# A change to a kernel

A Trainium2 kernel in Tile. Each change is traced through the code before it is run; then its result is given, and at the end why.

## The inputs

From the reference program:

~~~python
D_MODEL = 1024
BATCH = 1
SEQ = 512
DEPTH = 1
CHUNK = 64
QBLK = 128
A_QBLK = CHUNK
HEAD_DIM = 64
A_HEADS = 8
A_DIM = A_HEADS * HEAD_DIM
IDX_HEADS = 8
IDX_DIM = 64
TOPK_MAX = 256
B_HEADS = 8
B_DIM = B_HEADS * HEAD_DIM
C_HEADS = 4
C_HEAD_DIM = 128
C_DIM = C_HEADS * C_HEAD_DIM
N_MEM = 256
N_BRANCH = 3
D_FF = ((8 * D_MODEL // 3 + 255) // 256) * 256
REL_BUCKETS = 32
REL_MAX_DIST = 128
EPS = 1e-6
SPLIT_SIZES = (A_DIM, A_DIM, A_DIM, IDX_HEADS * IDX_DIM, IDX_DIM, IDX_HEADS,
               B_DIM, B_DIM, B_DIM, C_DIM, N_BRANCH * D_MODEL)
N_IN = sum(SPLIT_SIZES)
DEPTH_2 = 2
N_A = DEPTH_2 // 2
N_B = DEPTH_2 - N_A
PLE_DIM = 256
ROPE_THETA = 10000.0
A_HEADS_2 = 4
A_DQK = 128
A_DV = 256
A_QK = A_HEADS_2 * A_DQK
A_VW = A_HEADS_2 * A_DV
A_CONV = 4
A_CHUNK = 64
A_COLS = 2 * A_QK + 3 * A_VW + 2 * A_HEADS_2
B_KV_HEADS = 4
B_HD = 128
DILATED_GROUPS = ((128, 1), (512, 4), (2048, 16))
B_GROUPS = len(DILATED_GROUPS)
B_QW = B_GROUPS * B_KV_HEADS * B_HD
def setup_inputs(seed=0):
    out = dict(first_inputs(seed))
    for name, value in second_inputs(seed + 1).items():
        if name != "x":
            out[name + "_2"] = value
    return out
def setup_inputs(seed=0):
    import zlib
    import numpy as np
    out = dict(_drawn_inputs(seed))
    spreads = {}
    factors = {'b_gate': 8.0,
     'g_mem': 8.0,
     'g_mix_post': 3.319,
     'g_ffn_pre': 3.147,
     'g_ffn_post': 4.719,
     'hnorm_a_2': 3.598,
     'norm_kv_2': 8.0,
     'knorm_2': 8.0,
     'norm_b_2': 8.0,
     'qnorm_b_2': 8.0,
     'ple_norm_2': 7.307}
    for name, (base, spread) in spreads.items():
        noise = np.random.default_rng([zlib.crc32(name.encode()), seed]).standard_normal(out[name].shape)
        drawn = base * np.exp(spread * noise) if base else spread * noise
        out[name] = __import__('jax').numpy.asarray(drawn.astype(out[name].dtype))
    for name, factor in factors.items():
        out[name] = (out[name] * factor).astype(out[name].dtype)
    return out
~~~

## The kernel

This version passes the check below. Parts that the changes do not touch are left out, as marked.

~~~python
import math
from contextlib import ExitStack
import numpy as np
import concourse.bass as bass
import concourse.tile as tile
from concourse import mybir
from concourse import bass_isa
F32 = mybir.dt.float32
F32R = mybir.dt.float32r
BF = mybir.dt.bfloat16
AF = mybir.ActivationFunctionType
OP = mybir.AluOpType
PSUM = bass.MemoryType.PSUM
RMAX = bass_isa.ReduceOp.max
T = 512
# ... lines 16 to 28 left out
NV = _o
# ... lines 30 to 35 left out
def constants():
    p = np.arange(128)[:, None]
    c = np.arange(128)[None, :]
    m = {
        "ident": (p == c), "ones": np.ones((128, 128)),
        "stickneg": np.where(p >= c, NEG, 0.0),
        "chunkneg": np.where((c // 64) > (p // 64), NEG, 0.0),
        "causneg": np.where(p > c, NEG, 0.0),
    }
# ... lines 45 to 53 stand in the diff
    d3 = np.where((c - p >= 0) & ((c - p) % 4 == 0), 0.0, NEG)
    late = np.concatenate([cos2, sin2, d1, d2, d3], axis=1)
    return np.ascontiguousarray(cst, np.float32), np.ascontiguousarray(late, np.float32)
def rel_bucket(rel):
    nb, max_exact = 16, 8
    n = np.abs(rel)
    large = max_exact + (np.log(np.maximum(n, 1).astype(np.float32) / np.float32(max_exact))
# ... lines 61 to 68 left out
class K:
    def __init__(s, ctx, tc, A, dbg=None):
        s.ctx, s.tc, s.nc, s.A = ctx, tc, tc.nc, A
# ... lines 72 to 74 left out
        s.ready, s.share, s.pool_share, s.hi_dve = {}, 0.0, 0.0, False
        s.b4 = None
    def pool(s, name, bufs=1, space=None, ctx=None):
        kw = {"space": space} if space is not None else {}
        return (ctx or s.ctx).enter_context(s.tc.tile_pool(name=name, bufs=bufs, **kw))
# ... lines 80 to 92 left out
    def act(s, out, in_, func, **kw):
        i = s.nc.scalar.activation(out, in_, func, **kw)
        s.after(i, s.fence)
        s.since.append(i)
    def mm(s, out, l, r, start=False, stop=False):
        s.nc.tensor.matmul(out, l, r, start=start, stop=stop, skip_group_check=True)
    def mm3(s, out, l, r, start=False, stop=False):
        s.mm(out, l[0], r[0], start=start)
        s.mm(out, l[0], r[1])
        s.mm(out, l[1], r[0], stop=stop)
    def pre(s, *spec):
        nc = s.nc
        u = len(s.order)
        s.order.append(spec)
        raw = s.wraw.tile([128, 1024], F32, name="wraw")
        for c in ((0, 512), (512, 1024)) if u == 0 else ((0, 1024),):
            nc.sync.dma_start(raw[:, c[0]:c[1]], s.A["W"][u][:, c[0]:c[1]])
        hi = s.whp.tile([128, 1024], F32R, name="wh")
        lo = s.wlp.tile([128, 1024], F32R, name="wl")
# ... lines 112 to 117 stand in the diff
            nc.vector.tensor_copy(hi, raw)
        else:
            nc.scalar.activation(hi, raw, AF.Copy)
        s.share += s.pool_share
        if s.share >= 1.0:
            s.share -= 1.0
            nc.gpsimd.tensor_tensor(lo, raw, hi.bitcast(F32), op=OP.subtract)
        else:
            nc.vector.tensor_tensor(lo, raw, hi.bitcast(F32), op=OP.subtract)
        s.ready[spec] = hi, lo
    def w(s, *spec):
        if spec not in s.ready:
            s.pre(*spec)
        return s.ready.pop(spec)
    def blk(s, u, b, m=128):
        return (u[0][:, b * m:(b + 1) * m], u[1][:, b * m:(b + 1) * m])
    def fm_g(s, spec, xs, evac, n=T, m=128, cut=3, view=False):
        u = s.w(*spec)
        ps = s.dps.tile([128, T], F32, name="dps")
        po = ps.rearrange("p (i c) -> p i c", i=4) if view else ps[:m, :n]
        for k in range(8):
            s.mm3(po, s.blk(u, k, m), (xs[0][:, k, :n], xs[1][:, k, :n]), k == 0, k == 7)
            if k == cut:
                yield
        evac(ps)
        yield
    def fm(s, *args, **kw):
        for _ in s.fm_g(*args, **kw):
            pass
    def fm4_g(s, wname, c0s, xs, evac, ks=range(8), mid=None, banks=None, view=False):
        with ExitStack() as c:
            if banks:
                pt = banks()
                pss = [pt[:, T * i:T * i + T] for i in range(4)]
            else:
                pp = s.b4 or s.pool("fm4", 4, PSUM, ctx=c)
                pss = [pp.tile([128, T], F32, name="b4") for _ in range(4)]
# ... lines 155 to 165 left out
            s.drain(g)
            for m in range(4):
                evac(m, pss[m])
    def fm4(s, *args, **kw):
        s.drain(s.fm4_g(*args, **kw))
# ... lines 171 to 173 left out
        for n, _ in enumerate(g):
# ... lines 175 to 178 left out
    def weave(main, fill):
        for n in main:
            for _ in range(n):
                next(fill, None)
    @staticmethod
    def drain(g):
        for _ in g:
            pass
    def split(s, hi, lo, src, scale=None):
        nc = s.nc
        if scale is None:
            nc.scalar.activation(hi, src, AF.Copy)
            nc.vector.tensor_tensor(lo, src, hi.bitcast(F32), op=OP.subtract)
        else:
            nc.scalar.activation(hi, src, AF.Copy, scale=scale)
            nc.vector.scalar_tensor_tensor(lo, src, scale, hi.bitcast(F32), op0=OP.mult, op1=OP.subtract)
    def vec(s, name, i=0):
        return s.vecs[:, VEC[name] + i:VEC[name] + i + 1]
    def cst(s, name):
        return s.csts[:, CST[name]:CST[name] + 128]
    def silu(s, z, ps, bc, gain=None):
        nc = s.nc
        nc.vector.tensor_tensor(z, ps, bc, op=OP.mult)
        e = s.tmp.tile([128, T], F32, name="t512")
        s.act(e, z, AF.Exp, scale=-1.0)
        s.act(e, e, AF.Ln, bias=1.0)
        s.act(e, e, AF.Exp, scale=-1.0)
        if gain is None:
            nc.vector.tensor_tensor(z, z, e, op=OP.mult)
        else:
            nc.vector.scalar_tensor_tensor(z, z, gain, e, op0=OP.mult, op1=OP.mult)
    def ssq(s, src, n=T, eng=None):
        nc = s.nc
        with ExitStack() as c:
            sqp = s.pool("sq", 2, ctx=c)
            acc = None
            for j in range(4):
                sq = sqp.tile([128, 2, T], F32, name="sq")[:, :, :n]
# ... lines 217 to 221 left out
            S = s.tmp.tile([128, T], F32, name="t512")[:, :n]
# ... lines 223 to 227 left out
            S[0] = s.ssp.tile([128, T], F32, name="ss")
            nc.scalar.activation(S[0], src, AF.Square)
        else:
            t = s.tmp.tile([128, T], F32, name="t512")
            nc.scalar.activation(t, src, AF.Square)
            nc.vector.tensor_tensor(S[0], S[0], t, op=OP.add)
    def colsum(s, hi, lo, pool=None):
        ps = pool.tile([128, T], F32, name="ops") if pool else s.aps.tile([128, T], F32, name="aps")
        s.mm(ps, s.onesr, hi, start=True)
        s.mm(ps, s.onesr, lo, stop=True)
        return ps
    def rstd_g(s, S, n, D, bcp=None, cols=True):
        nc = s.nc
        nt = n // 128
        ps = s.aps.tile([128, T], F32, name="aps")
        bc = (bcp or s.bcp).tile([128, T], F32, name="bc")
# ... lines 244 to 253 left out
        cl = (bcp or s.bcp).tile([128, 4], F32, name="cols")
        nc.gpsimd.tensor_tensor(cl[:, :nt], v[:, :nt], s.mhalf[:, :nt], op=OP.pow)
        yield
        ps2 = s.aps.tile([128, T], F32, name="aps")
# ... lines 258 to 269 left out
    def xsplit(s, src, g, n=T, to=None, ks=range(8)):
        hi, lo = to or s.xs
        for k in ks:
            s.split(hi[:, k, :n], lo[:, k, :n], src[:, k, :n], s.vec(g, k))
        return hi, lo
# ... lines 275 to 284 left out
        nc, A = s.nc, s.A
        s.ctx.enter_context(s.tc.manual_schedule(engines={mybir.EngineType.PE}))
        s.const = s.pool("const")
        s.wraw = s.pool("wraw", 2)
# ... lines 289 to 292 left out
        s.tmp = s.pool("tmp", 4)
        s.small = s.pool("small", 4)
        s.bcp = s.pool("bc", 2)
        s.ssp = s.pool("ss", 1)
        s.dps = s.pool("dps", 3, PSUM)
        s.aps = s.pool("aps", 1, PSUM)
        dr = s.pool("scratch", 1, bass.MemoryType.DRAM)
        s.pw = [dr.tile([128, 8, T], F32, name="pw%d" % l) for l in range(2)]
        s.xs = (xsp.tile([128, 8, T], F32R, name="xh"), xsp.tile([128, 8, T], F32R, name="xl"))
# ... lines 302 to 306 left out
        s.epsc = s.const.tile([128, 1], F32, name="epsc")
# ... lines 308 to 313 left out
        z = s.tmp.tile([128, T], F32, name="t512")
        s.nc.vector.memset(z, 0.0)
        z = z.bitcast(BF)
        ps = s.aps.tile([128, T], F32, name="aps")
        for _ in range(n):
            s.mm(ps, z[:, 0:128], z[:, 0:T], True, True)
    def mixers(s):
        nc, A = s.nc, s.A
        with ExitStack() as ph:
# ... lines 323 to 336 left out
            nc.vector.tensor_copy(s.onesr, s.cst("ones"))
            nc.vector.tensor_copy(s.identb, s.cst("ident"))
# ... lines 339 to 362 left out
            S = [None]
# ... lines 364 to 368 left out
    def post_ev(s, r, S, m, ps, prev=None):
# ... lines 370 to 378 left out
        bc, _ = s.rstd_from(S[0], T, 1024, cols=False)
        s.S = [None]
        for k in range(8):
            t = s.tmp.tile([128, T], F32, name="t512")
# ... lines 383 to 399 left out
    def up(s, *args):
        s.drain(s.up_g(*args))
# ... lines 402 to 404 left out
        us, pss = {}, {}
        def prods(m, ks):
            if m // 2 not in us:
                us[m // 2] = s.w("rows", wname, m // 2)
            if m not in pss:
                pss[m] = s.dps.tile([128, T], F32, name="dps")
            for k in ks:
                s.mm3(pss[m], s.blk(us[m // 2], 4 * (m % 2) + k), (yh[:, k], yl[:, k]), k == 0, k == 3)
# ... lines 413 to 423 left out
                    t = s.tmp.tile([128, T], F32, name="t512")
# ... lines 425 to 429 left out
    def tokmajor_g(s, xs, wspecs, evac, ntt=4):
        with ExitStack() as c:
            pp = s.b4 or s.pool("vps", ntt, PSUM, ctx=c)
            pss = [pp.tile([128, T], F32, name="b4") for _ in range(ntt)]
# ... lines 434 to 444 left out
    def stack(s, S, src):
        nc = s.nc
        for hh in range(2):
            r, o = slice(64 * hh, 64 * hh + 64), slice(64 - 64 * hh, 128 - 64 * hh)
            nc.scalar.activation(S[hh][r], src[r], AF.Copy)
            nc.vector.tensor_tensor(S[hh][o], src[r], S[hh][r].bitcast(F32), op=OP.subtract)
# ... lines 451 to 457 left out
    def dsa_mem(s, x, iqc):
        nc, A = s.nc, s.A
# ... lines 460 to 463 left out
        with ExitStack() as br:
# ... lines 465 to 469 left out
                t = s.tmp.tile([128, T], F32, name="t512")[:, :n]
# ... lines 471 to 473 left out
            with ExitStack() as c:
# ... lines 475 to 477 left out
                def ev(m, ps):
                    q = wk.tile([128, T], F32, name="q")
                    nc.vector.tensor_tensor(q, ps, s.bc, op=OP.mult)
                    s.stack(iqs[2 * m:2 * m + 2], q)
                def mid():
                    yield
                    S = s.ssq(x, eng=nc.gpsimd)
                    yield
                    yield
                    s.bc, s.cols = yield from s.rstd_g(S, T, 1024)
# ... lines 488 to 493 left out
                def ev(ps):
                    k32 = wk.tile([128, T], F32, name="q")
                    nc.vector.tensor_tensor(k32[0:64], ps[0:64], s.bc[0:64], op=OP.mult)
                    nc.vector.tensor_tensor(k32[64:128], ps[0:64], s.bc[0:64], op=OP.mult)
                    s.split(ikh, ikl, k32)
                    nc.vector.scalar_tensor_tensor(iwT, ps[64:72], 8 ** -0.5, s.bc[64:72], op0=OP.mult, op1=OP.mult)
# ... lines 500 to 512 left out
                    def ev(t, ps):
                        s.split(mv[0][:, t], mv[1][:, t], ps, mstat["c"][:, t:t + 1])
                    def mid():
                        mstat["b"], mstat["c"] = yield from s.rstd_g(Sm, 256, 1024, bcp=mp)
# ... lines 517 to 523 left out
                    pt = s.aps.tile([128, T], F32, name="aps")
# ... lines 525 to 550 left out
                s.drain(fill)
# ... lines 552 to 554 left out
            G = s.gp.tile([128, 8, T], F32, name="G")
            with ExitStack() as c:
# ... lines 557 to 564 left out
                def logits(h):
                    z = wk.tile([128, 2, T], F32, name="z")
                    for m in range(2):
                        zp = zps.tile([128, T], F32, name="zps")
                        s.mm3(zp, [k[:, h, 128 * m:128 * m + 128] for k in mk], cq[h], True, True)
                        nc.scalar.activation(z[:, m], zp, AF.Copy)
                    mx = s.tmp.tile([128, T], F32, name="t512")
# ... lines 572 to 581 left out
                    S = [w1.tile([128, T], F32R, name="S%d" % i) for i in range(2)]
# ... lines 583 to 590 left out
                    rd = s.tmp.tile([128, T], F32, name="t512")
                    s.act(rd, dp, AF.Ln)
                    s.act(rd, rd, AF.Exp, scale=-1.0)
                    y = s.y32.tile([128, T], F32, name="y32")
# ... lines 595 to 597 left out
                def main():
                    for h in range(4):
                        logits(h)
                        yield 4 if h else 3
                        if h:
                            values(h - 1)
                    yield 4
                    values(3)
                    yield 1
# ... lines 607 to 612 left out
                s.drain(fill)
# ... lines 614 to 627 left out
        for lo, n, ii in ((0, 512, (0,)), (512, 512, (1, 3)), (1024, 256, (2,))):
            ps = s.aps.tile([128, T], F32, name="aps")
# ... lines 630 to 636 left out
    def stick_branch(s, br):
        nc = s.nc
        s.mark("stick")
        s.pool_share, s.hi_dve = 1.0, True
# ... lines 641 to 646 left out
        def ev(t, ps):
            p = ps.rearrange("p (h d) -> p h d", h=8)
            s.split(v[:, t, :, 0:64], v[:, t, :, 64:128], p, s.cols[:, t:t + 1])
        s.drain(s.tokmajor_g(s.xs, ("tm", "w_in", 3144), ev))
        s.gates_sigmoid(2, s.GC)
        pr = s.prp
        wk = s.pool("bw", 3, ctx=br)
        w1 = s.pool("bw1", 1, ctx=br)
        zpp = s.pool("zps", 1, PSUM, ctx=br)
        ops = s.pool("ops", 1, PSUM, ctx=br)
        pairs, st, ys = {}, {}, {}
        def proj(j):
            QS = [pr.tile([128, T], F32R, name="S%d" % i) for i in range(2)]
            KH = pr.tile([128, 2, T], F32R, name="H")
            KL = pr.tile([128, T], F32R, name="L")
            pairs[j] = QS, KH, KL
            def evq(ps):
                q = s.tmp.tile([128, T], F32, name="t512")
# ... lines 665 to 667 left out
                k = s.tmp.tile([128, T], F32, name="t512")
# ... lines 669 to 672 left out
        def logits(h):
            j, hh = divmod(h, 2)
            QS, KH, KL = pairs[j]
# ... lines 676 to 701 left out
                ps = pool.tile([128, T], F32, name=("aps" if pool is s.aps else "dps"))
# ... lines 703 to 717 left out
                ys[j] = s.y32.tile([128, T], F32, name="y32")
            r = slice(64 * hh, 64 * hh + 64)
            t = s.tmp.tile([128, T], F32, name="t512")
# ... lines 721 to 752 left out
        s.drain(proj(0))
        u = s.up_g("w_up_c", s.yC[0], s.yC[1], s.GC, True)
        m = s.mask_g()
        for _ in range(3):
# ... lines 757 to 761 left out
        s.drain(f)
# ... lines 763 to 769 left out
            q = s.tmp.tile([128, T], F32, name="t512")
# ... lines 771 to 773 left out
            k = s.tmp.tile([128, T], F32, name="t512")
# ... lines 775 to 778 left out
    def dsa_branch(s, br):
        nc, A = s.nc, s.A
        s.mark("dsa")
        s.pool_share, s.hi_dve = 0.5, False
# ... lines 783 to 788 left out
        def ev(t, ps):
            s.split(v[:, t, :, 0:64], vl[:, t], ps.rearrange("p (h d) -> p h d", h=8), s.cols[:, t:t + 1])
        s.drain(s.tokmajor_g(s.xs, ("tm", "w_in", 1024), ev))
        s.gates_sigmoid(1, s.GB)
        wk = s.pool("aw", 2, ctx=br)
        w1 = s.pool("aw1", 1, ctx=br)
        zpp = s.pool("zps", 1, PSUM, ctx=br)
        ops = s.pool("ops", 1, PSUM, ctx=br)
        st, ys = {}, {}
# ... lines 798 to 817 left out
            mx = s.tmp.tile([128, T], F32, name="t512")
# ... lines 819 to 844 left out
                ys[j] = s.y32.tile([128, T], F32, name="y32")
            rd = s.tmp.tile([128, T], F32, name="t512")
# ... lines 847 to 856 left out
        def main():
# ... lines 858 to 863 left out
            s.drain(f)
# ... lines 865 to 869 left out
        def fill():
            yield from s.dsa_proj(1)
            yield from u
            st["y"], st["G"] = s.ynew(), s.gp.tile([128, 8, T], F32, name="G")
            g = s.gates_g(0, st["G"])
            yield from s.dsa_proj(2)
            for _ in range(2):
                yield next(g)
            yield from s.dsa_proj(3)
            yield from g
        u = s.up_g("w_up_b", s.yB[0], s.yB[1], s.GB, False)
        for _ in range(3):
# ... lines 882 to 885 left out
        s.drain(f)
        s.drain(ua[0])
        s.pool_share = 0.0
    def ffn(s):
        nc = s.nc
        s.mark("ffn")
        xs = s.xs
        with ExitStack() as ph:
# ... lines 894 to 897 left out
            def mid():
                yield
                yield
                yield
                st["bc"] = (yield from s.rstd_g(s.S[0], T, 1024, cols=False))[0]
                s.table(SILU)
            r = rp.tile([128, 8, T], F32, name="r")
            S = [None]
            def gate(pg):
                g = wk.tile([128, T], F32, name="g")
                nc.vector.tensor_tensor(g, pg, st["bc"], op=OP.mult)
                s.act(g, g, AF.Silu)
                nc.gpsimd.tensor_tensor(g, g, st["bc"], op=OP.mult)
# ... lines 911 to 914 left out
                def act(i, g, pu):
                    f = wk.tile([128, T], F32, name="f")
                    nc.vector.tensor_tensor(f, pu, g, op=OP.mult)
                    s.split(fh[:, i], fl[:, i], f)
# ... lines 919 to 921 left out
                    def ev(m, ps):
                        if m < 2:
                            gs[m] = gate(ps)
                        else:
                            act(m - 2, gs[m - 2], ps)
# ... lines 927 to 936 left out
                    ps = s.dps.tile([128, T], F32, name="dps")
# ... lines 938 to 949 left out
    def mlstm(s):
        nc, A = s.nc, s.A
        s.mark("mlstm")
        xs = s.xs
        with ExitStack() as ph:
            qp = s.pool("mq", 1, ctx=ph)
            st = {}
            def mid():
                yield
                yield
                yield
                st["bc"], st["cols"] = yield from s.rstd_g(s.S[0], T, 1024)
                s.S = [None]
# ... lines 963 to 975 left out
                    nc.vector.tensor_tensor(c[:, 4:], ps, st["bc"], op=OP.mult)
# ... lines 977 to 1004 left out
                pt = s.aps.tile([128, T], F32, name="aps")
                for t in range(4):
                    nc.tensor.transpose(pt[:, 4 * t:4 * t + 4], u[:, 128 * t:128 * t + 128], s.cst("ident")[0:4, 0:4])
# ... lines 1008 to 1019 left out
            for g in range(2):
                s.drain(s.tokmajor_g(xs, ("tm2", "w_in_a_2", 1024 + 512 * g), lambda t, ps: s.split(
# ... lines 1022 to 1027 left out
            with ExitStack() as c2:
# ... lines 1029 to 1061 left out
                def values(h):
                    Eh, El, eb = hs[h]
                    sls = [slice(TOFF[i], TOFF[i] + TW[i]) for i in range(4)]
                    dn = s.aps.tile([128, T], F32, name="aps")
# ... lines 1066 to 1068 left out
                    d = s.tmp.tile([128, T], F32, name="t512")
                    nc.scalar.activation(d, dn, AF.Abs)
                    sq = []
                    for k in range(2):
                        nm = s.dps.tile([128, T], F32, name="dps")
# ... lines 1074 to 1078 left out
                        sq.append(s.tmp.tile([128, T], F32, name="t512"))
# ... lines 1080 to 1085 left out
                def norm(h):
                    sq, d = hs.pop(h)
                    S = s.aps.tile([128, T], F32, name="aps")
# ... lines 1089 to 1097 left out
                def main():
# ... lines 1099 to 1114 left out
                    s.drain(out)
                ys = [View(lambda k, t=t: t[:, :, 128 * k:128 * k + 128]) for t in (v, vl)]
                def ev(m, ps):
                    nc.vector.tensor_tensor(s.h[:, m], ps, s.h[:, m], op=OP.add)
                    s.ssq_add(s.S, s.h[:, m])
                def fill():
                    for m in range(8):
                        yield from s.fm_g(("fm2", "w_in_a_2", 3072 + 128 * m, 128), xs,
                                          lambda ps: s.silu(z[m], ps, bc, s.vec("hnorm", m)))
                out = s.fm4_g("w_out_a_2", [128 * m for m in range(4)], ys, ev, view=True,
                              banks=lambda: zpp.tile([128, 4 * T], F32, name="z"))
# ... lines 1126 to 1129 left out
    def ple_proj(s, l, between):
        nc, A = s.nc, s.A
        s.mark("plep")
        with ExitStack() as ph:
            pp = s.pool("plep", 1, ctx=ph)
            wk = s.pool("pleo", 2, ctx=ph)
            praw = pp.tile([128, 2, T], F32, name="praw")
            nc.sync.dma_start(praw, A["p"][l])
            ph_ = pp.tile([128, 2, T], F32R, name="ph")
# ... lines 1139 to 1144 left out
                    ps = s.dps.tile([128, T], F32, name="dps")
# ... lines 1146 to 1152 left out
    def ple(s, l):
        nc, A = s.nc, s.A
        s.mark("ple%d" % l)
        with ExitStack() as ph:
            pp = s.pool("ple", 1, ctx=ph)
            wk = s.pool("plew", 3, ctx=ph)
# ... lines 1159 to 1161 left out
            ks = range(8)
            s.xsplit(s.h, "ple_norm%d" % l, to=xs, ks=ks)
            st = {}
            def mid():
                yield
                yield
                st["bc"] = (yield from s.rstd_g(s.S[0], T, 1024, cols=False))[0]
                s.S = [None]
                s.table(SIGM)
            def ev(m, ps, c=slice(0, T)):
                g = wk.tile([128, T], F32, name="g")[:, c]
                nc.vector.tensor_tensor(g, ps[:, c], st["bc"][:, c], op=OP.mult)
                s.act(g, g, AF.Sigmoid)
# ... lines 1175 to 1180 stand in the diff
            s.fm4("w_ple_gate_2", [(l, 128 * m) for m in range(4)], xs, ev, ks=ks, mid=mid)
            for m in range(4, 7 if l else 8):
                s.fm(("pleg", l, m), xs, lambda ps: ev(m, ps))
            if l == 0:
                s.table(EXPLN)
            else:
                u = s.w("pleg", l, 7)
                ps = [s.dps.tile([128, T], F32, name="dps") for _ in range(2)]
                for i, c in enumerate((slice(0, 256), slice(256, T))):
                    for k in range(8):
                        s.mm3(ps[i][:, c], s.blk(u, k), (xs[0][:, k, c], xs[1][:, k, c]), k == 0, k == 7)
                    ev(7, ps[i], c)
        if s.dbg: s.dbg("h%d" % (2 + 2 * l), s.h)
    def dilated(s):
# ... lines 1195 to 1326 stand in the diff
                nc.vector.tensor_tensor(m4, m4, lw[:, :, :128], op=OP.max)
                nc.vector.tensor_tensor(m4[:, 1:], m4[:, 1:], lw[:, :3, 128:], op=OP.max)
                mb = wk.tile([128, T], F32, name="mb")
                nc.gpsimd.partition_all_reduce(mb, mx, 128, RMAX)
                b4 = mb.rearrange("p (i c) -> p i c", i=4)
                bp = mb.rearrange("p (a c) -> p c a", c=4)
                nc.vector.tensor_tensor(lw[:, :, :128], lw[:, :, :128], b4, op=OP.subtract)
                nc.vector.tensor_tensor(lw[:, :3, 128:], lw[:, :3, 128:], b4[:, 1:], op=OP.subtract)
                for g in range(2):
                    nc.vector.tensor_tensor(lc[:, :, g], lc[:, :, g], bp, op=OP.subtract)
# ... lines 1337 to 1353 stand in the diff
                    n = 256 if i < 3 else 128
                    s.mm(ot[:, 128 * i:128 * i + n], v[:, i, hsl], a[:, 256 * i:256 * i + n], i == 0, i == 3)
# ... lines 1356 to 1362 stand in the diff
                nc.vector.tensor_tensor(t, ot, t, op=OP.add)
                rd = s.tmp.tile([128, T], F32, name="t512")
# ... lines 1365 to 1396 stand in the diff
                    us[m // 2] = s.w("rows2", "w_out_b_2", m // 2)
                if m not in pss:
# ... lines 1399 to 1429 stand in the diff
        out[:] = a.transpose(1, 2, 0, 3).reshape(128, 1024)
    elif kind == "ffo":
        w = inp["w_ffn_out"][0]
        half, u = spec[1], spec[2]
        a = w[1408 * half:1408 * half + 1408].reshape(11, 128, 8, 128).transpose(2, 0, 1, 3).reshape(88, 128, 128)
        out[:] = a[8 * u:8 * u + 8].transpose(1, 0, 2).reshape(128, 1024)
    elif kind == "fm4":
        w, cs, ks = inp[spec[1]], spec[2], spec[3]
        w = w[0] if w.ndim == 3 and spec[1] != "w_ple_gate_2" else w
        for m, c0 in enumerate(cs):
# ... lines 1440 to 1453 left out
def host_arrays(inp, order):
    def cols(v, n):
        return np.asarray(v, np.float32).reshape(n, 128).T
    vec = np.zeros((128, NV), np.float32)
# ... lines 1458 to 1471 left out
    put("b_f", inp["b_gate_a_2"][0][4:, None])
    def fmaj(a, nk):
        return np.ascontiguousarray(a.T.reshape(nk, 128, a.shape[0]).transpose(1, 0, 2))
    p = np.arange(128)[:, None]
    c = np.arange(T)[None, :]
    relb = np.ascontiguousarray(inp["rel_bias"][rel_bucket(p - c)].transpose(2, 0, 1))
    W = np.zeros((N_UNITS, 128, 1024), np.float32)
# ... lines 1479 to 1488 stand in the diff
        k.run()
        assert len(k.order) <= N_UNITS
        return k.order
def kernel(**inputs):
    import concourse.bacc as _bacc
    import concourse.tile as _tile
    from concourse.bass_utils import run_bass_kernel_spmd as _run
    inp = {n: np.asarray(a) for n, a in inputs.items()}
    nc = _bacc.Bacc("TRN2", target_bir_lowering=False, num_devices=1)
    A = {n: nc.dram_tensor("in_" + n, sh, F32, kind="ExternalInput").ap() for n, sh in SHAPES.items()}
    A["out"] = nc.dram_tensor("out_0", (128, 8, T), F32, kind="ExternalOutput").ap()
# ... lines 1500 to 1505 left out
~~~

## The check

Each version is built for the chip and then run in the instruction-level simulator with its race detector on. The run must end, and the outputs must be finite and agree with the reference within bounds. A version can fail by a data race, a semaphore race, a deadlock, NaN or inf, wrong values, a read of memory that it has not written, or a refusal by the build. The simulator fills memory that was never written with NaN and refuses most reads of bytes that still belong to an earlier tile. Tile gives a tile its slot at its first write; tiles of one tag take their slots in the order in which the code first writes them, while other ready work may be reordered; a deadlock over slots is found when the kernel is built. The race detector takes semaphore waits and drains, with what follows from them, as order. Queue order serves between TensorE's matmuls and transposes, except in the row-tile case below; on another engine it does not order a compute instruction's write after an earlier compute instruction's read, whatever the distance. It also counts as data races, when nothing orders them, two engines on one PSUM bank and 32-partition quadrant, reads included; two matmuls from different row tiles of one tiling mode into one bank and quadrant; and two Pool instructions in which different Q7 cores both read or both write the same 16 partitions, the cores being counted from each operand's start partition. A wait on an engine's compute instruction covers its earlier compute instructions. Most reads of SBUF or PSUM bytes last written under another tensor's name are refused, padding included.

## Change 1, to the kernel above

~~~diff
--- before.py
+++ after.py
@@ -45,9 +45,9 @@
     cst = np.concatenate([np.asarray(m[n], np.float32) for n in CST], axis=1)
     inv = (10000.0 ** (-np.arange(0, 128, 2, dtype=np.float32) / np.float32(128))).astype(np.float32)
     ang = np.arange(T, dtype=np.float32)[:, None] * inv[None, :]
-    cos, sin = np.cos(ang).T, np.sin(ang).T
-    cos2 = np.concatenate([cos, cos], 0)
-    sin2 = np.concatenate([sin, -sin], 0)
+    cos, sin = np.cos(ang).reshape(128, 4, 64), np.sin(ang).reshape(128, 4, 64)
+    cos2 = np.concatenate([cos, cos], 2).reshape(128, 512)
+    sin2 = np.concatenate([-sin, sin], 2).reshape(128, 512)
     c2 = np.arange(256)[None, :]
     d1 = np.where((c2 - p >= 0) & (c2 - p <= 128), 0.0, NEG)
     d2 = np.where(c - p >= 0, 0.0, NEG)
@@ -112,6 +112,13 @@
         if u == 0:
             for c in (slice(0, 512), slice(512, 1024)):
                 s.split(hi[:, c], lo[:, c], raw[:, c])
+            s.ready[spec] = hi, lo
+            return
+        if spec[0] in ("quad", "fmg"):
+            n = 2 if spec[0] == "quad" else 8
+            for i in range(n):
+                c = slice(1024 // n * i, 1024 // n * (i + 1))
+                s.split(hi[:, c], lo[:, c], raw[:, c], s.vec(spec[-1], spec[3] * n + i))
             s.ready[spec] = hi, lo
             return
         if s.hi_dve:
@@ -1175,6 +1182,7 @@
                 nc.vector.tensor_tensor(g, g, pw[:, m, c], op=OP.mult)
                 nc.vector.tensor_tensor(s.h[:, m, c], s.h[:, m, c], g, op=OP.add)
                 if l == 0:
+                    s.split(s.xs[0][:, m], s.xs[1][:, m], s.h[:, m])
                     s.ssq_add(s.S, s.h[:, m])
                 else:
                     nc.sync.dma_start(A["out"][:, m, c], s.h[:, m, c])
@@ -1195,132 +1203,153 @@
         nc, A = s.nc, s.A
         s.mark("dil")
         xs = s.xs
-        s.pool_share = 0.5
+        s.pool_share = 0.0
         with ExitStack() as ph:
             kp = s.pool("dk", 1, ctx=ph)
             late = kp.tile([128, 1536], F32, name="late")
             nc.sync.dma_start(late, A["late"])
             cs = late[:, :1024]
             d1, d23 = late[:, 1024:1280], late[:, 1280:1536]
+            ck = kp.tile([128, 1024], F32, name="ck")
             kT = kp.tile([128, 4, T], F32, name="kT")
             kTp = kp.tile([128, 4, T], F32, name="kTp")
             v = kp.tile([128, 4, T], F32, name="v")
             vq = kp.tile([128, 4, T], F32, name="vq")
             zsb = kp.tile([128, 4, T], F32, name="zs")
-            y32 = kp.tile([128, 4, T], F32, name="y32")
-            st = {}
-            todo = []
-            def rope(ps, cs, dst, dstp, x, pool):
-                nc.vector.tensor_tensor(x, ps, st["bc"], op=OP.mult)
-                sq = s.tmp.tile([128, T], F32, name="t512")
-                sqh = pool.tile([128, T], F32R, name="sqh")
-                sql = pool.tile([128, T], F32R, name="sql")
-                nc.scalar.activation(sq, x, AF.Square)
-                nc.scalar.activation(sqh, x, AF.Square)
-                nc.vector.tensor_tensor(sql, sq, sqh.bitcast(F32), op=OP.subtract)
-                t1 = s.tmp.tile([128, T], F32, name="t512")
-                t2 = s.tmp.tile([128, T], F32, name="t512")
-                nc.gpsimd.tensor_tensor(t1, x, cs[:, :T], op=OP.mult)
-                nc.vector.tensor_tensor(t2[0:64], x[64:128], cs[64:128, T:], op=OP.mult)
-                nc.vector.tensor_tensor(t2[64:128], x[0:64], cs[0:64, T:], op=OP.mult)
-                nc.gpsimd.tensor_tensor(x, t1, t2, op=OP.add)
-                def rest():
-                    a = s.colsum(sqh, sql)
-                    r = s.tmp.tile([128, T], F32, name="t512")
-                    s.act(r, a, AF.Ln, scale=1.0 / 128, bias=s.epsc)
-                    s.act(r, r, AF.Exp, scale=-0.5)
-                    if dstp is not None:
-                        nc.vector.tensor_tensor(dstp, x.rearrange("p (a c) -> p c a", c=4),
-                                                r.rearrange("p (a c) -> p c a", c=4), op=OP.mult)
-                    if dst is not None:
-                        nc.gpsimd.tensor_tensor(dst, x, r, op=OP.mult)
-                todo.append(rest)
-            def flush(n=99):
-                while todo and n:
-                    todo.pop(0)()
-                    n -= 1
-            s.xsplit(s.h, "norm_kv")
-            def mid():
-                yield
-                st["bc"], st["cols"] = yield from s.rstd_g(s.S[0], T, 1024)
-                s.S = [None]
-            with ExitStack() as c:
-                kq = s.pool("kq", 4, ctx=c)
-                s.b4 = s.pool("b4", 4, PSUM, ctx=c)
-                ck = s.pool("ck", 1, ctx=c).tile([128, 1024], F32, name="ck")
-                nc.scalar.activation(ck, cs, AF.Copy, scale=s.vec("knorm"))
-                nc.scalar.activation(cs, cs, AF.Copy, scale=s.vec("qnorm"))
-                s.fm4("w_kv_2", [128 * h for h in range(4)], xs, lambda h, ps: rope(
-                    ps, ck, kT[:, h], kTp[:, h].rearrange("p (c a) -> p c a", c=4), kT[:, h], kq), mid=mid)
-                n = 0
-                for _ in s.tokmajor_g(xs, ("tm2", "w_kv_2", 512), lambda t, ps: nc.scalar.activation(
-                        v[:, t], ps, AF.Copy, scale=st["cols"][:, t:t + 1])):
-                    n += 1
-                    if n >= 4:
-                        flush(1)
-            s.b4 = None
-            bc = st["bc"]
+            y32 = kT
             wk = s.pool("dw", 1, ctx=ph)
             w2 = s.pool("dw2", 2, ctx=ph)
-            s.pool_share = 1.0
-            for t in range(4):
+            q3 = s.pool("dq", 3, ctx=ph)
+            xp = s.pool("dx", 5, ctx=ph)
+            s.b4 = s.pool("b4", 4, PSUM, ctx=ph)
+            rg = s.tmp.tile([128, T], F32, name="t512")
+            nc.sync.dma_start(rg, A["rg"])
+            for i, t in ((0, ck), (1, cs)):
+                nc.vector.tensor_tensor(
+                    t.rearrange("p (w c f) -> p w c f", w=2, c=4), cs.rearrange("p (w c f) -> p w c f", w=2, c=4),
+                    rg[:, 256 * i:256 * i + 256].rearrange("p (w f) -> p w f", w=2).unsqueeze(2).to_broadcast([128, 2, 4, 128]),
+                    op=OP.mult)
+            cols = kp.tile([128, 8], F32, name="cl8")
+            col2 = kp.tile([128, 4], F32, name="cl2")
+            bc = s.bcp.tile([128, T], F32, name="bc")
+            def rstd_g():
+                S = s.S[0]
+                s.S = [None]
+                ps = s.aps.tile([128, T], F32, name="aps")
+                for t in range(4):
+                    s.mm(ps[:, t:t + 1], S[:, 128 * t:128 * t + 128], s.cst("ones")[:, 0:1], True, True)
+                    s.mm(ps[:, 4 + t:5 + t], S[:, t:T:4], s.cst("ones")[:, 0:1], True, True)
+                m = s.small.tile([128, 8], F32, name="rv8")
+                nc.scalar.activation(m, ps[:, :8], AF.Copy)
+                s.act(cols, m, AF.Ln, scale=1.0 / 1024, bias=s.epsc)
+                s.act(cols, cols, AF.Exp, scale=-0.5)
+                nc.vector.tensor_tensor(col2, cols[:, 4:], cols[:, 4:], op=OP.mult)
+                yield
+                ps2 = s.aps.tile([128, T], F32, name="aps")
+                for t in range(4):
+                    nc.tensor.transpose(ps2[:, 128 * t:128 * t + 128],
+                                        cols[:, t:t + 1].to_broadcast([128, 128]), s.cst("ident"))
+                nc.vector.tensor_copy(bc, ps2)
+                yield
+            def quad(wname, c0s, gain, hooks, classes=True):
+                pss = [s.b4.tile([128, T], F32, name="b4") for _ in range(4)]
+                for k in range(8):
+                    if k % 2 == 0:
+                        u = s.w("quad", wname, tuple(c0s), k // 2, gain)
+                    c = slice(512 * (k % 2), 512 * (k % 2) + 512)
+                    for t in range(4):
+                        r = slice(t, T, 4) if classes else slice(128 * t, 128 * t + 128)
+                        s.mm3(pss[t], (xs[0][:, k, r], xs[1][:, k, r]), (u[0][:, c], u[1][:, c]), k == 0, k == 7)
+                    for f in hooks.get(k, ()):
+                        f()
+                return pss
+            def rope(pss, tab):
+                ss = w2.tile([128, 4, 4], F32, name="rss")
+                X = []
                 for c in range(4):
-                    nc.sync.dma_start(vq[32 * t:32 * t + 32, c, :], v[c:128:4, t, :])
-            s.xsplit(s.h, "norm_b")
+                    x = xp.tile([128, 4, 128], F32, name="rx")
+                    nc.scalar.activation(x, pss[c].rearrange("p (j f) -> p j f", j=4), AF.Copy)
+                    X.append(x)
+                for c in range(4):
+                    x = X[c]
+                    for j in range(4):
+                        sq = w2.tile([128, 128], F32, name="rsq")
+                        nc.scalar.activation(sq, x[:, j], AF.Square, accum_out=ss[:, c, j:j + 1])
+                    t1 = s.tmp.tile([128, T], F32, name="t512")
+                    t2 = s.tmp.tile([128, T], F32, name="t512")
+                    nc.vector.tensor_tensor(
+                        t1.rearrange("p (j f) -> p j f", j=4), x,
+                        tab[:, 128 * c:128 * c + 128].unsqueeze(1).to_broadcast([128, 4, 128]), op=OP.mult)
+                    t2v = t2.rearrange("p (j h f) -> p j h f", j=4, h=2)
+                    xv = x.rearrange("p j (h f) -> p j h f", h=2)
+                    for i in range(2):
+                        nc.vector.tensor_tensor(
+                            t2v[:, :, i], xv[:, :, 1 - i],
+                            tab[:, 512 + 128 * c + 64 * i:576 + 128 * c + 64 * i].unsqueeze(1).to_broadcast([128, 4, 64]),
+                            op=OP.mult)
+                    nc.vector.tensor_tensor(x.rearrange("p j f -> p (j f)"), t1, t2, op=OP.add)
+                f = w2.tile([128, 4, 4], F32, name="rf")
+                nc.vector.tensor_tensor(f, ss, col2.unsqueeze(2).to_broadcast([128, 4, 4]), op=OP.mult)
+                s.act(f, f, AF.Ln, scale=1.0 / 128, bias=s.epsc)
+                s.act(f, f, AF.Exp, scale=-0.5)
+                nc.vector.tensor_tensor(f, f, cols[:, 4:].unsqueeze(2).to_broadcast([128, 4, 4]), op=OP.mult)
+                for c in range(4):
+                    nc.vector.tensor_tensor(X[c], X[c], f[:, c].unsqueeze(2).to_broadcast([128, 4, 128]), op=OP.mult)
+                return X
+            def turned(X, j):
+                ps = s.dps.tile([128, T], F32, name="dps")
+                for c in range(4):
+                    nc.tensor.transpose(ps[:, 128 * c:128 * c + 128], X[c][:, j], s.cst("ident"))
+                return ps
+            def keys():
+                for h in range(4):
+                    ps = turned(XK, h)
+                    nc.scalar.activation(kTp[:, h], ps, AF.Copy)
+                    nc.vector.tensor_copy(kT[:, h].rearrange("p (a c) -> p c a", c=4),
+                                          ps.rearrange("p (c a) -> p c a", c=4))
             qt = {}
-            def qev(h, g, ps):
-                x = w2.tile([128, T], F32, name="rx")
-                if g == 0:
-                    qt[h] = (w2.tile([128, T], F32, name="q1"), w2.tile([128, 4, 2, 128], F32, name="q23"))
-                    rope(ps, cs, qt[h][0], None, x, w2)
-                else:
-                    rope(ps, cs, None, qt[h][1][:, :, g - 1, :], x, w2)
-            def q_g(h, g):
-                n = 0
-                for _ in s.fm_g(("fm2", "w_in_b_2", 512 * g + 128 * h, 128), xs, lambda ps: qev(h, g, ps), cut=3):
-                    n += 1
-                    if n == 2 and len(todo) > 1:
-                        flush(1)
-                    yield
-            def z_g(m):
-                n = 0
-                for _ in s.fm_g(("fm2", "w_in_b_2", 1536 + 128 * m, 128), xs, lambda ps: s.silu(zsb[:, m], ps, bc), cut=3):
-                    n += 1
-                    if n == 1:
-                        flush(1)
-                    yield
-            def fill():
-                for h in range(1, 4):
-                    for g in range(3):
-                        yield from q_g(h, g)
-                for m in range(4):
-                    yield from z_g(m)
-            for g in range(3):
-                s.drain(q_g(0, g))
-            zpp = s.pool("zps", 1, PSUM, ctx=ph)
+            def queries(X, tiles):
+                for j, (h, g) in enumerate(tiles):
+                    if g == 0:
+                        qt[h] = q3.tile([128, T], F32, name="q1"), q3.tile([128, 4, 2, 128], F32, name="q23")
+                    ps = turned(X, j).rearrange("p (c a) -> p c a", c=4)
+                    if g == 0:
+                        nc.vector.tensor_copy(qt[h][0].rearrange("p (a c) -> p c a", c=4), ps)
+                    else:
+                        nc.scalar.activation(qt[h][1][:, :, g - 1, :], ps, AF.Copy)
+            QS = [[(h, g) for h in range(4) for g in range(3)][4 * i:4 * i + 4] for i in range(3)]
+            def qquad(i, hooks):
+                return rope(quad("w_in_b_2", [512 * g + 128 * h for h, g in QS[i]], "norm_b", hooks), cs)
+            def z_tile(m):
+                u = s.w("fmg", "w_in_b_2", 1536 + 128 * m, 0, "norm_b")
+                ps = s.dps.tile([128, T], F32, name="dps")
+                for k in range(8):
+                    s.mm3(ps, s.blk(u, k), (xs[0][:, k], xs[1][:, k]), k == 0, k == 7)
+                s.silu(zsb[:, m], ps, bc)
             sc = 128 ** -0.5
             hs = {}
             def logits(h):
                 q1, q23 = qt[h]
-                zt = zpp.tile([128, 4 * T], F32, name="z")
+                l = w2.tile([128, 4 * T], F32, name="l")
+                zb = [s.b4.tile([128, T], F32, name="b4") for _ in range(4)]
                 for i in range(4):
                     n = 256 if i < 3 else 128
-                    s.mm(zt[:, 256 * i:256 * i + n], kT[:, h, 128 * i:128 * i + 128], q1[:, 128 * i:128 * i + n],
-                         start=i in (0, 2), stop=True)
+                    s.mm(zb[i // 2][:, 256 * (i % 2):256 * (i % 2) + n], kT[:, h, 128 * i:128 * i + 128],
+                         q1[:, 128 * i:128 * i + n], start=i in (0, 2), stop=True)
                 for c in range(4):
-                    s.mm(zt[:, 1024 + 256 * c:1280 + 256 * c], kTp[:, h, 128 * c:128 * c + 128],
+                    s.mm(zb[2 + c // 2][:, 256 * (c % 2):256 * (c % 2) + 256], kTp[:, h, 128 * c:128 * c + 128],
                          q23[:, c].rearrange("p g a -> p (g a)"), start=c in (0, 2), stop=True)
-                l = w2.tile([128, 4 * T], F32, name="l")
                 lw = l[:, :1024].rearrange("p (i c) -> p i c", i=4)
                 lc = l[:, 1024:].rearrange("p (c g a) -> p c g a", c=4, g=2)
-                zw = zt[:, :1024].rearrange("p (i c) -> p i c", i=4)
-                nc.vector.scalar_tensor_tensor(lw[:, :3], zw[:, :3], sc, d1.unsqueeze(1).to_broadcast([128, 3, 256]),
-                                               op0=OP.mult, op1=OP.add)
-                nc.vector.scalar_tensor_tensor(lw[:, 3, :128], zw[:, 3, :128], sc, d1[:, :128],
-                                               op0=OP.mult, op1=OP.add)
-                nc.vector.scalar_tensor_tensor(l[:, 1024:].rearrange("p (c n) -> p c n", c=4),
-                                               zt[:, 1024:].rearrange("p (c n) -> p c n", c=4), sc,
-                                               d23.unsqueeze(1).to_broadcast([128, 4, 256]), op0=OP.mult, op1=OP.add)
+                def masked(o, z, d, n, m):
+                    nc.vector.scalar_tensor_tensor(
+                        l[:, o:o + n * m].rearrange("p (i c) -> p i c", i=n), z[:, :n * m].rearrange("p (i c) -> p i c", i=n),
+                        sc, d[:, :m].unsqueeze(1).to_broadcast([128, n, m]), op0=OP.mult, op1=OP.add)
+                masked(0, zb[0], d1, 2, 256)
+                masked(512, zb[1], d1, 1, 256)
+                masked(768, zb[1][:, 256:], d1, 1, 128)
+                masked(1024, zb[2], d23, 2, 256)
+                masked(1536, zb[3], d23, 2, 256)
                 mx = wk.tile([128, T], F32, name="mx")
                 nc.vector.tensor_tensor(mx.rearrange("p (a c) -> p c a", c=4), lc[:, :, 0], lc[:, :, 1], op=OP.max)
                 m4 = mx.rearrange("p (i c) -> p i c", i=4)
@@ -1337,17 +1366,15 @@
                 s.act(l[:, :896], l[:, :896], AF.Exp)
                 s.act(l[:, 1024:], l[:, 1024:], AF.Exp)
                 a23 = wk.tile([128, T], F32, name="a23")
-                nc.gpsimd.tensor_tensor(a23.rearrange("p (c a) -> p c a", c=4), lc[:, :, 0], lc[:, :, 1], op=OP.add)
+                nc.vector.tensor_tensor(a23.rearrange("p (c a) -> p c a", c=4), lc[:, :, 0], lc[:, :, 1], op=OP.add)
                 ws = wk.tile([128, T], F32, name="ws")
                 w4 = ws.rearrange("p (i c) -> p i c", i=4)
                 nc.vector.tensor_tensor(ws.rearrange("p (i b c) -> p i b c", i=4, c=4), a23.rearrange("p (c i b) -> p i b c", c=4, i=4),
                                         lw[:, :, :128].rearrange("p i (b c) -> p i b c", c=4), op=OP.add)
-                nc.gpsimd.tensor_tensor(w4[:, 1:], w4[:, 1:], lw[:, :3, 128:], op=OP.add)
-                S = [wk.tile([128, T], F32R, name="S%d" % i) for i in range(2)]
-                s.split(S[0], S[1], ws)
-                hs[h] = l, a23, S
+                nc.vector.tensor_tensor(w4[:, 1:], w4[:, 1:], lw[:, :3, 128:], op=OP.add)
+                hs[h] = l, a23, ws
             def values(h):
-                a, a23, S = hs.pop(h)
+                a, a23, ws = hs.pop(h)
                 ot = s.dps.tile([128, T], F32, name="dps")
                 hsl = slice(128 * h, 128 * h + 128)
                 for i in range(4):
@@ -1356,7 +1383,8 @@
                 oc = s.dps.tile([128, T], F32, name="dps")
                 for c in range(4):
                     s.mm(oc[:, 128 * c:128 * c + 128], vq[:, c, hsl], a23[:, 128 * c:128 * c + 128], c == 0, c == 3)
-                dn = s.colsum(S[0], S[1])
+                dn = s.aps.tile([128, T], F32, name="aps")
+                s.mm(dn, s.cst("ones"), ws, True, True)
                 t = s.tmp.tile([128, T], F32, name="t512")
                 nc.scalar.activation(t.rearrange("p (a c) -> p c a", c=4),
                                      oc.rearrange("p (c a) -> p c a", c=4), AF.Copy)
@@ -1365,32 +1393,12 @@
                 s.act(rd, dn, AF.Ln)
                 s.act(rd, rd, AF.Exp, scale=-1.0)
                 nc.vector.tensor_tensor(y32[:, h], t, rd, op=OP.mult)
-            def main():
-                yield 4
-                for h in range(4):
-                    logits(h)
-                    yield 3
-                    if h:
-                        values(h - 1)
-                    if h < 3:
-                        yield 3
-                yield 99
-                for h in range(3):
-                    finish(h)
-                next(out)
-                next(out)
-                next(out)
-                values(3)
             def finish(h):
                 nc.vector.tensor_tensor(y32[:, h], y32[:, h], zsb[:, h], op=OP.mult)
                 s.split(xs[0][:, h], xs[1][:, h], y32[:, h])
             def ev(m, ps):
                 nc.vector.tensor_tensor(s.h[:, m], ps, s.h[:, m], op=OP.add)
                 s.ssq_add(s.S, s.h[:, m])
-            out = s.fm4_g("w_out_b_2", [128 * m for m in range(4)], xs, ev, ks=range(4), banks=lambda: zpp.tile(
-                [128, 4 * T], F32, name="z"))
-            s.weave(main(), fill())
-            s.pool_share = 0.0
             us, pss = {}, {}
             def prods(m, ks):
                 if m // 2 not in us:
@@ -1399,31 +1407,68 @@
                     pss[m] = s.dps.tile([128, T], F32, name="dps") if m < 7 else s.aps.tile([128, T], F32, name="aps")
                 for k in ks:
                     s.mm3(pss[m], s.blk(us[m // 2], 4 * (m % 2) + k), (xs[0][:, k], xs[1][:, k]), k == 0, k == 3)
-            for m in (4, 5, 6):
+            r = rstd_g()
+            pk = quad("w_kv_2", [128 * h for h in range(4)], "norm_kv", {2: [lambda: next(r)], 4: [lambda: next(r)]})
+            XK = rope(pk, ck)
+            X0 = qquad(0, {5: [keys]})
+            X1 = qquad(1, {5: [lambda: queries(X0, QS[0])]})
+            logits(0)
+            z_tile(0)
+            pv = quad("w_kv_2", [512 + 128 * h for h in range(4)], "norm_kv", {5: [lambda: queries(X1, QS[1])]}, False)
+            for t in range(4):
+                nc.scalar.activation(v[:, t], pv[t], AF.Copy, scale=cols[:, t:t + 1])
+                for c in range(4):
+                    nc.sync.dma_start(vq[32 * t:32 * t + 32, c, :], v[c:128:4, t, :])
+            logits(1)
+            z_tile(1)
+            X2 = qquad(2, {2: [lambda: values(0)], 6: [lambda: values(1)]})
+            z_tile(2)
+            z_tile(3)
+            for h in range(2):
+                finish(h)
+            queries(X2, QS[2])
+            logits(2)
+            out = s.fm4_g("w_out_b_2", [128 * m for m in range(4)], xs, ev, ks=range(4))
+            for m in (4, 5):
+                prods(m, range(2))
+            logits(3)
+            next(out)
+            next(out)
+            values(2)
+            finish(2)
+            next(out)
+            values(3)
+            finish(3)
+            for m in (4, 5):
+                prods(m, (2,))
+            for m in (6, 7):
                 prods(m, range(3))
-            finish(3)
             s.drain(out)
-            for m in (4, 5, 6):
+            for m in (4, 5, 6, 7):
                 prods(m, (3,))
                 ev(m, pss[m])
-            prods(7, range(4))
-            ev(7, pss[7])
+            s.b4 = None
             s.pool_share = 1.0
         if s.dbg: s.dbg("h3", s.h)
 def unit_array(inp, spec):
     kind = spec[0]
     out = np.zeros((128, 1024), np.float32)
-    if kind in ("fm", "fm2", "pleg"):
+    if kind in ("fm", "fm2", "pleg", "fmg"):
         if kind == "pleg":
             w, c0, m = inp["w_ple_gate_2"][spec[1]], 128 * spec[2], 128
         else:
-            w, c0, m = inp[spec[1]], spec[2], spec[3]
+            w, c0, m = inp[spec[1]], spec[2], 128 if kind == "fmg" else spec[3]
             w = w[0] if w.ndim == 3 else w
         out[:, :8 * m] = w[:, c0:c0 + m].reshape(8, 128, m).transpose(1, 0, 2).reshape(128, 8 * m)
     elif kind in ("tm", "tm2"):
         w, c0, kk = inp[spec[1]], spec[2], spec[3]
         w = w[0] if w.ndim == 3 else w
         out[:] = w[256 * kk:256 * kk + 256, c0:c0 + 512].reshape(2, 128, 512).transpose(1, 0, 2).reshape(128, 1024)
+    elif kind == "quad":
+        w, cs, kk = inp[spec[1]], spec[2], spec[3]
+        w = w[0] if w.ndim == 3 else w
+        for i, c0 in enumerate(cs):
+            out.reshape(128, 2, 4, 128)[:, :, i] = w[256 * kk:256 * kk + 256, c0:c0 + 128].reshape(2, 128, 128).transpose(1, 0, 2)
     elif kind in ("rows", "rows2"):
         w, j = inp[spec[1]][0], spec[2]
         a = w[:, 256 * j:256 * j + 256].reshape(4, 128, 2, 128)
@@ -1479,10 +1524,12 @@
     for i, spec in enumerate(order):
         W[i] = unit_array(inp, spec)
     cst, late = constants()
+    rg = np.concatenate([np.concatenate([g, np.roll(g, 64)]) for g in (inp["knorm_2"].reshape(-1), inp["qnorm_b_2"].reshape(-1))])
+    rg = np.ascontiguousarray(np.broadcast_to(rg, (128, 512)), np.float32)
     return {"W": W, "x": fmaj(inp["x"][0], 8), "mem": fmaj(inp["mem"][0], 8), "vec": vec, "cst": cst, "late": late,
-            "relb": relb, "p": np.stack([fmaj(inp["p_2"][l][0], 2) for l in range(2)])}
+            "relb": relb, "rg": rg, "p": np.stack([fmaj(inp["p_2"][l][0], 2) for l in range(2)])}
 SHAPES = {"W": (N_UNITS, 128, 1024), "x": (128, 8, T), "mem": (128, 8, 256), "vec": (128, NV), "cst": (128, NCST),
-          "late": (128, 1536), "relb": (8, 128, T), "p": (2, 128, 2, T)}
+          "late": (128, 1536), "rg": (128, 512), "relb": (8, 128, T), "p": (2, 128, 2, T)}
 def emit(tc, A, dbg=None):
     with ExitStack() as ctx:
         k = K(ctx, tc, A, dbg)
~~~

### Trace

1. The diff, hunk by hunk.
 - `constants`: `cos2`/`sin2` become token-major [128,512], four classes of 128 columns.
 - `pre`: the specs "quad" and "fmg" split the weights with a gain column from `vecs`.
 - `ple` ev, l == 0: writes `s.xs[0][:, m]`, `s.xs[1][:, m]` from `s.h`.
 - `dilated`, set-up: `ck` moves to `kp`, `y32 = kT`, new pools dq(3), dx(5), b4(4 PSUM) moves from `ctx=c` to `ctx=ph`; pools kq, ck, zps and the tags sqh/sql go; new tiles cl8, cl2, `bc`, `rg`.
 - `dilated`, projections: `quad`, `rope`, `turned`, `keys`, `queries`, `z_tile`.
 - `logits`: four "b4" banks in place of the "z" tile; `a23` and the `w4` add move to VectorE; `ws` stays fp32.
 - `values`: `dn` is one fp32 matmul.
 - Tail: `main`/`fill` are replaced by a straight sequence with new places for `prods`, `values`, `out`.
 - `unit_array`, `host_arrays`, `SHAPES`: "quad", "fmg", "rg".

2. Rope tables. Token 4p+c lies at partition p, class c, since `reshape(128, 4, 64)` of [512,64] gives row p, class c = token 4p+c. `quad` with `r = slice(t, T, 4)` puts tokens t, t+4, ... on partitions 0..127 of bank t, so class t, partition p is token 4p+t. These agree. The first half is x0·cos + x1·(−sin), the second x1·cos + x0·sin. The old code put +sin on rows 0..63, read with input x[0:64] and written to rows 64..127, so the signs match. The gain for the sin half is rolled by 64 and so belongs to the partner element. This closes.

3. Weight gain. For "quad" n = 2, each slice is 512 wide, and the column is `spec[3] * 2 + i`: kk = 0 gives 0,1 and kk = 3 gives 6,7. The host packs rows 256kk+128i to half i. "fmg" has spec[3] = 0, n = 8, columns 0..7. `spec[-1]` is the gain name in both. Correct.

4. The norm factor. `col2` is the squared rstd of the strided columns; f = (ss·rstd²/128 + eps)^−0.5 · rstd, applied to unnormalised x. That equals rstd of x·rstd, times x·rstd. ss is taken before x is overwritten, and Tile tracks that same-tile order. The v quad uses classes=False and `cols[:, t:t + 1]`, the contiguous sums. Correct.

5. Does `ple` overwrite operands still being read? ev for l = 0 writes `s.xs` while later `fm` calls read `xs`. Which tiles `xs` names stands in left-out lines 1159 to 1161; `to=xs` lets it be another pair. Nothing printed shows a fault.

6. PSUM count in `dilated`: dps 3 + aps 1 + b4 4 = 8 banks, exactly the eight of the Trainium skill's PSUM page. SBUF: `y32` (8 KiB), S0/S1 (4 KiB), sqh/sql/rx twice (12 KiB) go; `ck` (4), dx (10), a third q1/q23 (6) and about 1.3 KiB of small tiles come. Growth is negative here, so space is no concern.

7. `y32 = kT`: `values(h)` writes `y32[:, h]` after `logits(h)` has read `kT[:, h]`, and logits(3) reads only row 3. The write after read is tracked by Tile on one tile. Closed.

8. Slots of "rx", 5 buffers, 4 per rope. XK is read by `keys` at k = 5 of the next quad, before X0's rope; X0 by `queries` in qquad(1) before X1's; X1 in the v quad before X2's. No more than 4 are needed at once beyond freed ones. "q1"/"q23" with 3: h = 3 takes h = 0's slot after logits(0). "l" with 2: h = 2 takes l(0) after values(0). All close.

9. "a23" and "ws" have one buffer, and logits(1) precedes values(0). a23(1) waits for values(0), which is a hook at k = 2 of qquad(2). What PE must get through before then is logits(1)'s matmuls, z_tile(1) and three quad steps. The quad needs the b4 banks, freed by `masked` into the second "l", ahead of a23. z_tile(1) takes dps, and VectorE work may be reordered past the waiting a23 write. No cycle.

10. "dps" slots, 3 buffers (`s.dps = s.pool("dps", 3, PSUM)`), in the tail. PE is under `manual_schedule`, so its order is the code's.
 - `queries(X2, QS[2])`: four `turned` tiles, each copied out at once; all slots can be freed.
 - `for m in (4, 5): prods(m, range(2))`: pss[4] and pss[5] are first written. Their remaining accesses are `prods(m, (2,))`, `prods(m, (3,))` and `ev(m, pss[m])`, all after values(3). Two slots held.
 - logits(3): b4 only. `next(out)` twice: b4 only, as `s.b4` is set.
 - values(2): `ot = s.dps.tile(...)` is written by four matmuls, the third slot. Then `oc = s.dps.tile(...)` needs a fourth.

11. Can `ot` be released before `oc` is written? Its only reader is `nc.vector.tensor_tensor(t, ot, t, op=OP.add)`, and that `t` is filled by the activation from `oc`. So ot's release waits on oc. Can pss[4] or pss[5] go? Both wait for later matmuls behind the oc matmuls in PE order, and k = 2 moreover needs `finish(2)`, which needs values(2). Every one of the three slots waits on oc, and oc waits on one of them.

12. Did an earlier arrangement avoid this? In the old code `values(3)` came before `for m in (4, 5, 6): prods(...)`, so ot and oc never met held accumulators. Here values(0) and values(1) inside qquad(2) have all three slots in turn, with z_tile(1) already able to drain. The first failure point is values(2). Tag order does not help: no reorder gives a fourth bank.

13. Remaining places: pss[6] on dps and pss[7] on aps would come after values(3), and `dn` frees aps first. The vq DMAs read `v` after its activation, and the "rg" DMA fills a t512 tile read by the gain multiply; both are tracked.

14. Weighing: the numeric rewrites hold in steps 2 to 4, and the unseen `xs` in `ple` stays open but would show only in a run. The dps cycle in values(2) is there on every schedule, because PE order is fixed, and it is met while the kernel is being built. The forecast is a deadlock over slots.

Verdict before the run: it deadlocks (chance of passing: 4 in 100).

### Result

The version deadlocked.

~~~text
DeadlockException: Deadlock detected!
Tile wh_11427 (needed by I-11429, InstActivation from kernel.py::127) is waiting for a slot of tag 'wh' (without tag= or offset=, a tile's tag is its name) of pool 'wh' (bufs=3); all of that tag's slots are held by wh_11150, wh_11261, wh_11307.
Tile wraw_11485 (needed by I-11486, InstDMACopy from kernel.py::109) is waiting for a slot of tag 'wraw' (without tag= or offset=, a tile's tag is its name) of pool 'wraw' (bufs=2); all of that tag's slots are held by wraw_11425, wraw_11455.
Tile dps_11242 (needed by I-11243, InstMatmult from kernel.py::98) is waiting for a slot of tag 'dps' (without tag= or offset=, a tile's tag is its name) of pool 'dps' (bufs=3); all of that tag's slots are held by dps_11154, dps_11161, dps_11237.
Tile a23_11198 (needed by I-11199, InstTensorTensor from kernel.py::1369) is waiting for a slot of tag 'a23' (without tag= or offset=, a tile's tag is its name) of pool 'dw' (bufs=1); all of that tag's slots are held by a23_11143.
If the tiles on a line above must be live at the same time, raise bufs= for their tag or give some of them another tag.
  line 1547, in kernel: with _tile.TileContext(nc, schedule_with_timeline_sim=True) as tc:
~~~

## Trying a fix

Steps 10 and 11 found this. dps_11154 and dps_11161 are `pss[4]` and `pss[5]`, dps_11237 is `ot`, and dps_11242 is `oc`, asking for a fourth of three slots. a23_11198 waits on `values(2)`; the wh and wraw tiles belong to later work queued behind it.

~~~diff
--- before.py
+++ after.py
@@ -1430,6 +1430,5 @@
             logits(2)
             out = s.fm4_g("w_out_b_2", [128 * m for m in range(4)], xs, ev, ks=range(4))
-            for m in (4, 5):
-                prods(m, range(2))
+            prods(4, range(2))
             logits(3)
             next(out)
@@ -1440,7 +1439,6 @@
             values(3)
             finish(3)
-            for m in (4, 5):
-                prods(m, (2,))
-            for m in (6, 7):
+            prods(4, (2,))
+            for m in (5, 6, 7):
                 prods(m, range(3))
             s.drain(out)
~~~

Only `pss[4]` is held across `values(2)` and `values(3)`, so `ot` and `oc` fit the other two dps slots. After them `pss[5]` and `pss[6]` take those slots and `pss[7]` takes aps. In wh, `us[2]`, the second unit of `out` and `us[3]` make three, its limit. The sums are unchanged. The open risk is a fault the deadlock hid, above all the new `s.xs` writes in `ple`, whose `xs` is unseen. Chance of passing: 83 in 100.

The patched version passed the check.

The run confirms that `pss[4]`, `ot` and `oc` fit three slots, and it shows no fault from the `s.xs` writes in `ple`; the patched version was not run on a chip. The patch cures the deadlock, giving up the early k = 0, 1 products of m = 5. Opening m = 4 after `values(3)` too would also free the slots.

"the wh and wraw tiles belong to later work" is too wide: wh_11150, numbered before dps_11154, is likely `us[2]`. "the second unit of `out`" is a guess at left-out lines of `fm4_g`.

## Why change 1 failed

A tile holds its slot until its last access, and under `manual_schedule` TensorE takes its matmuls in the order of the code. An accumulator opened early therefore keeps its slot through all that the code puts before its last product. Before the change `values(3)`, the last routine to need `ot` and `oc` together, came ahead of the first `prods`, so no `prods` accumulator was open beside that pair.

On a chip. The build stops while the instructions are being ordered, so no program exists and nothing reaches a chip.

The trace in hindsight. The cause was reached before the run: steps 10 and 11 decided it, and the ids of the message confirm that point. Recounted: the PSUM pools take 3 + 1 + 4 = 8 banks, and SBUF in step 6 is 24 KiB gone against about 21.3 KiB added. Step 5 rested on left-out lines for the identity of `xs` in `ple` and stayed open; the patched version keeps that added line and passes, which settles the doubt for the check. Step 12 says too much of the old code, that `ot` and `oc` never met held accumulators: when `values(0)`, `values(1)` and `values(2)` ran there, the woven `fm_g` of `fill` stood at its cut with one dps tile open, and with `ot` and `oc` that made three, which fits. Step 9 closed the `a23` wait of `logits(1)` rightly: the patched version keeps both hooks where they were, and the wait in the message is that of `logits(3)`, a follower of the `dps` cycle.

To carry over. When accumulation groups are opened early in a fixed TensorE order, count the slots they hold at each later routine that needs several tiles of the same tag at once, and check whether its first tile can be freed before its second is written.
